# A change to a kernel

A Trainium2 kernel in raw Bass. Each change is traced through the code before it is run; then its result is given, and at the end why.

## The inputs

From the reference program:

~~~python
D_MODEL = 1024
BATCH = 1
SEQ = 256
DEPTH = 2
HEAD_DIM = 64
A_HEADS = 8
A_KV = 2
B_HEADS = 8
B_KV = 2
C_HEADS = 16
D_FF = 2816
GRID_W = 64
Q_BLOCK = 128
WINDOW = 128
NA_KH = 8
NA_KW = 16
ROPE_THETA = 10000.0
EPS = 1e-6
EVEN_IN = (A_HEADS + 2 * A_KV + B_HEADS + 2 * B_KV) * HEAD_DIM
EVEN_OUT = (A_HEADS + B_HEADS) * HEAD_DIM
ODD_IN = 3 * C_HEADS * HEAD_DIM
ODD_OUT = C_HEADS * HEAD_DIM
NEG_INF = -1e30
DEPTH_2 = 1
N_META = 16
BLK = 128
META_BLK = BLK
MLA_HEADS = 6
MLA_Q_RANK = 256
MLA_KV_RANK = 128
MLA_NOPE = 64
MLA_ROPE = 32
MLA_V = 64
DIFF_HEADS = 4
DIFF_QK = 32
DIFF_V = 2 * DIFF_QK
SWA_HEADS = 6
SWA_KV_HEADS = 2
SWA_HD = 64
REL_BUCKETS = 32
REL_MAX_DIST = 128
N_BIAS_HEADS = DIFF_HEADS + SWA_HEADS
D_FF_2 = -(-(8 * D_MODEL) // (3 * 256)) * 256
NEG_INF_2 = -1e30
D_IN = sum(IN_WIDTHS)
IN_OFFSETS = tuple(sum(IN_WIDTHS[:i + 1]) for i in range(len(IN_WIDTHS) - 1))
D_MIX = MLA_HEADS * MLA_V + DIFF_HEADS * DIFF_V + SWA_HEADS * SWA_HD
def setup_inputs(seed=0):
    out = dict(first_inputs(seed))
    for name, value in second_inputs(seed + 1).items():
        if name != "x":
            out[name + "_2"] = value
    return out
def setup_inputs(seed=0):
    import zlib
    import numpy as np
    out = dict(_drawn_inputs(seed))
    spreads = {}
    factors = {'a_q_norm': 5.744,
     'a_k_norm': 6.304,
     'b_sink': 8.0,
     'c_rel_bias': 2.761,
     'attn_norm_2': 3.943,
     'mla_q_norm_2': 8.0,
     'mla_kv_norm_2': 8.0,
     'diff_lambda_2': 64.0,
     'diff_subln_2': 39.177,
     'swa_sinks_2': 43.236,
     'ffn_norm_2': 4.041,
     'final_norm_2': 8.119}
    for name, (base, spread) in spreads.items():
        noise = np.random.default_rng([zlib.crc32(name.encode()), seed]).standard_normal(out[name].shape)
        drawn = base * np.exp(spread * noise) if base else spread * noise
        out[name] = __import__('jax').numpy.asarray(drawn.astype(out[name].dtype))
    for name, factor in factors.items():
        out[name] = (out[name] * factor).astype(out[name].dtype)
    return out
~~~

## The kernel

This version passes the check below. Parts that the changes do not touch are left out, as marked.

~~~python
import math
from contextlib import ExitStack
import numpy as np
import concourse.bass as bass
from concourse import mybir
F32 = mybir.dt.float32
F32R = mybir.dt.float32r
ACT = mybir.ActivationFunctionType
ALU = mybir.AluOpType
AX = mybir.AxisListType
P = 128
D = 1024
SEQ = 256
TT = SEQ // P
KT = D // P
FF = 2816
FT = FF // P
RING = 6
BLK = 1024
# ... lines 20 to 22 left out
GRID_W = 64
ROWS = SEQ // GRID_W
KH, KW = 8, 16
META = 16
KEYS2 = SEQ + META
KEY_AT = (0, P + META)
META_AT = P
SEEN = (P + META, KEYS2)
# ... lines 31 to 33 left out
N_BIAS = 10
REACH = KEYS2 - 1
NB_DIST = REACH + SEQ + 1
# ... lines 37 to 54 left out
M_DK, M_DV, M_SK, M_SV, M_CKV, M_KR, M_KRR, M_TMP1, M_TMP2, M_V, M_SQ, M_ROT = (
    0, 256, 512, 640, 768, 896, 928, 1056, 1088, 1120, 1504, 1632)
MWORK = 2144
MROWS = 64
# ... lines 59 to 108 left out
def constants():
    parts = constant_parts()
# ... lines 111 to 160 left out
N_PB = 4
ALL_UNITS = EVEN_U + ODD_U + SECOND_U
SECOND_PAIRS = [SECOND_U[i:i + 2] for i in range(0, len(SECOND_U), 2)]
# ... lines 164 to 198 left out
def build(nc, a, out):
    ctx = ExitStack()
    with ctx:
# ... lines 202 to 237 left out
        dist_dram = nc.dram_tensor("dist_dram", [N_BIAS, 2, NB_DIST], F32, kind="Internal").ap()
        near_dram = nc.dram_tensor("near_dram", [16, GRID_W, 2 * ROWS - 1, GRID_W], F32, kind="Internal").ap()
        far_dram = nc.dram_tensor("far_dram", [N_BIAS, SEQ, KEYS2], F32, kind="Internal").ap()
        gu = ctx.enter_context(nc.psum_tensor("gu", [P, 2, 2, 512], F32))
# ... lines 242 to 306 left out
        gain_rows_loaded, gain_turned, gain_ready = sem("gain_rows_loaded"), sem("gain_turned"), sem("gain_ready")
        gains_loaded, ones_set = sem("gains_loaded"), sem("ones_set")
        bias_loaded = [sem(f"bias_loaded{i}") for i in range(N_BT)]
        x_loaded, consts_loaded, stored, dist_stored = sem("x_loaded"), sem("consts_loaded"), sem("stored"), sem("dist_stored")
        hi_done, lo_done, block_used = sem("hi_done"), sem("lo_done"), sem("block_used")
        squares, pool_step, rstd_ready, xn_ready = sem("squares"), sem("pool_step"), sem("rstd_ready"), sem("xn_ready")
        x_turned, h_hi, h_split, x_updated = sem("x_turned"), sem("h_hi"), sem("h_split"), sem("x_updated")
# ... lines 314 to 327 left out
        proj_ready, head_sums, head_rstd, prep_done = sem("proj_ready"), sem("head_sums"), sem("head_rstd"), sem("prep_done")
        meta_ready, job_done, job_copied = sem("meta_ready"), sem("job_done"), sem("job_copied")
        meta_exchanged = sem("meta_exchanged")
# ... lines 331 to 361 left out
        MIX = {
# ... lines 363 to 384 left out
        def _(sp):
            def load(n, slot, src, width):
# ... lines 387 to 389 left out
                sp.dma_start(dst, src).then_inc(loaded[slot], 16)
            def ffn_loads(n0, gate, up, down):
# ... lines 392 to 397 left out
                def rows(n, slot, f):
                    src = down[bass.ds(f * P, P), :].rearrange("p (k c) -> p k c", k=1)
# ... lines 400 to 402 left out
                first = 0
                if n0 == 0:
# ... lines 405 to 408 left out
                    first = 1
# ... lines 410 to 418 left out
            for t in range(TT):
                sp.dma_start(x_rows[:, t, :], a["x"][0, t * P:(t + 1) * P, :]).then_inc(x_loaded, 16)
            for step in PLAN:
                if step[0] == "ffn":
                    ffn_loads(FIRST[step[1]], *FFN_W[step[2]])
                if step[0] == "mix":
                    w_in, groups, w_out, _, _ = MIX[step[2]]
# ... lines 426 to 477 left out
        def _(pool):
# ... lines 479 to 483 left out
            def sum_inner_squares():
# ... lines 485 to 491 left out
                nc.gpsimd.tensor_tensor(acc[:, 0:SEQ], acc[:, 0:SEQ], acc[:, SEQ:2 * SEQ], ALU.add).then_inc(inner_added, 1)
# ... lines 493 to 515 left out
            def rows_rstd(done, count, rows, c, sem_out):
                pool.wait_ge(done, count)
# ... lines 518 to 524 left out
            def scale_latents():
# ... lines 526 to 536 left out
                nc.gpsimd.tensor_scalar(v, v, hrstd[0:MROWS, 4:5], None, ALU.mult).then_inc(latent_scaled, 1)
# ... lines 538 to 562 left out
            def axial_keys():
                pool.wait_ge(tables_ready, 1)
                pool.wait_ge(prep_done, 1)
                pool.wait_ge(proj_ready, 2)
                pool.wait_ge(head_rstd, 1)
                parts = lambda z: z.rearrange("p (h a c) -> p h a c", h=2, a=2)
# ... lines 569 to 595 left out
            def expand_biases():
# ... lines 597 to 599 left out
                for at, key, n in ((KEY_AT[0], 0, P), (KEY_AT[1], P, P), (META_AT, -META, META)):
                    table_at = 0 if at == META_AT else NB_DIST
                    src = bass.AP(dist_dram.tensor, table_at + REACH + key, [[2 * NB_DIST, N_BIAS], [-1, SEQ], [1, n]])
                    pool.dma_start(far_dram[:, :, at:at + n], src).then_inc(expanded, 16)
            def near_table():
                pool.wait_ge(x_updated, 4 * INDEX[2] + 4)
                n_rows = 2 * ROWS - 1
                for r in range(n_rows):
                    src = bass.AP(a["c_rel_bias"].tensor, (KH - ROWS + r) * 31 + KW - 1, [[15 * 31, 16], [-1, GRID_W], [1, GRID_W]])
                    pool.dma_start(near_dram[:, :, r, :], src).then_inc(near_gathered, 16)
                pool.wait_ge(near_gathered, 16 * n_rows)
                halves_of = [near_rows[GRID_W * i:GRID_W * (i + 1)].rearrange("p h r c -> p h (r c)") for i in range(2)]
                for g in range(2):
# ... lines 613 to 620 left out
                    for r in range(0, 4 * n_rows, 2):
                        nc.gpsimd.tensor_tensor(rows[:, r:r + 2], rows[:, r:r + 2], mask, ALU.add).then_inc(near_masked, 1)
# ... lines 623 to 629 left out
            def load_constants():
                pool.dma_start(const[:, P:], a["const"][:, P:N_CONST]).then_inc(consts_loaded, 16)
                for dst, src in [(k_gain, a["a_k_norm"][0]), (sub_gain, a["diff_subln_2"][0]),
                                 (sinks[:, 0:8], a["b_sink"][0]), (sinks[:, 8:14], a["swa_sinks_2"][0]),
                                 (lam_in, a["diff_lambda_2"][0].rearrange("a b -> (a b)"))]:
                    pool.dma_start(dst, src[None, :].broadcast_to([P, src.shape[0]])).then_inc(consts_loaded, 16)
                for dst, src in [(meta_x[0:META, :], a["meta_tokens_2"]), (onehot[:, 0:NB_DIST], a["onehot"][:, 0:NB_DIST]),
                                 (far_mask, a["onehot"][0:N_BIAS, NB_DIST:]), (onehot[:, NB_DIST:], a["rel_bias_2"])]:
                    pool.dma_start(dst, src).then_inc(consts_loaded, 16)
                g = a["mla_q_norm_2"][0].rearrange("(k z c) -> k z c", c=1, z=P)
                for dst, src in [(cq_gain_col[:, 0:1], g[0]), (cq_gain_col[:, 1:2], g[1]),
                                 (ckv_gain_col, a["mla_kv_norm_2"][0].rearrange("(z c) -> z c", c=1))]:
                    pool.dma_start(dst, src).then_inc(consts_loaded, 16)
# ... lines 643 to 661 left out
            def load_biases(b0, n):
                pool.wait_ge(expanded, 16 * 3)
                pool.wait_ge(near_stored, 64)
                for b in range(b0, b0 + n):
                    if b >= N_BT:
                        pool.wait_ge(max_ready, LAST_OF_BIAS[b - N_BT] + 1)
                    for i in range(2):
                        if b < 16:
                            dst = bias_t[GRID_W * i:GRID_W * (i + 1), b % N_BT, :, 0:SEQ]
                            src = bass.AP(near_dram.tensor, (b * GRID_W * (2 * ROWS - 1) + ROWS - 1 - i) * GRID_W,
                                          [[(2 * ROWS - 1) * GRID_W, GRID_W], [-2 * GRID_W, TT], [1, SEQ]])
                        else:
                            dst = bias_t[:, b % N_BT, i, 0:SEEN[i]]
                            head = b - 16 if b < 16 + DIFF_H else DIFF_H + SWA_ORDER[b - 16 - DIFF_H]
                            src = far_dram[head, i * P:(i + 1) * P, 0:SEEN[i]]
                        pool.dma_start(dst, src).then_inc(bias_loaded[b % N_BT], 16)
            nc.gpsimd.memset(minus_half, -0.5)
            nc.gpsimd.memset(ones, 1.0).then_inc(ones_set, 1)
            chain(nc.gpsimd.memset(meta_t[:, KT * 4 * META:].bitcast(F32), 0.0))
            for step in PLAN:
# ... lines 682 to 706 left out
                if step[0] == "mix" and step[2] == "second":
# ... lines 708 to 710 left out
                    head_norm(8, 4, 5, 128, MROWS)
# ... lines 712 to 719 left out
            chain(nc.gpsimd.tensor_scalar(mean_sq[:, c + 1:c + 2], last_means[:, 0:1], last_means[:, 1:2], EPS, ALU.add, ALU.add))
            power(rstd[:, c + 1:c + 2], mean_sq[:, c + 1:c + 2]).then_inc(out_rstd, 1)
        @block.scalar
        def _(act):
            def split_hi(n, slot, loads, w=BLK, first=False):
                act.wait_ge(loaded[slot], 16 * loads)
                if not first:
                    act.wait_ge(block_used, n - RING + 1)
                nc.scalar.activation(w_hi[:, slot, 0:w], w_raw[:, slot, 0:w], ACT.Copy).then_inc(hi_done, 1)
            def split_any(n):
                if n < BLOCKS:
                    split_hi(n, n % RING, loads_of(n), WIDTH_OF[n], n < RING)
            def norm(j):
                i, g = INDEX[j], GAIN_COL[j]
                if j == 0:
# ... lines 735 to 753 stand in the diff
                    act.wait_ge(gain_ready, 3)
                for b in range(4):
                    act.wait_ge(x_updated, 4 * i + b + 1)
                    for k in (2 * b, 2 * b + 1):
                        nc.scalar.activation(act_t[:, k, 0:SEQ], x[:, k, :], ACT.Copy, scale=gain_t[:, g + k:g + k + 1]).then_inc(h_hi, 1)
# ... lines 759 to 769 left out
            def meta_to_hi():
                act.wait_ge(meta_turned, 1)
                src = y[:, 2, 0:KT * META].rearrange("p (k c) -> p k c", k=KT)
                for d in range(2):
                    ins = nc.scalar.activation(meta_v[:, :, d, d, :], src, ACT.Copy)
# ... lines 775 to 800 left out
            def ffn(n0, tile0):
                copy_half(n0, 0, 0)
                copy_half(n0 + 1, 0, 1)
                split_any(n0 + 5)
# ... lines 805 to 808 left out
                split_any(n0 + 6)
                copy_half(n0 + 2, 1, 0)
                split_any(n0 + 7)
                tanh(tile0 + 1, 1)
                copy_half(n0 + 3, 1, 1)
                split_any(n0 + 8)
                hidden_to_hi(tile0 + 1, None, 1)
                split_any(n0 + 9)
# ... lines 817 to 820 left out
                        def split(c):
                            split_hi(base + c, (n0 + 3 * b + c) % RING, i + loads_of(n0 + 3 * b + c))
# ... lines 823 to 833 left out
                split_any(n - 2)
                tanh(tile0 + FT - 2, 0)
                copy_half(n - 7, 0, 1)
                split_any(n - 1)
                hidden_to_hi(tile0 + FT - 2, n - 6, 0)
                split_any(n)
                copy_half(n - 5, 1, 0)
                split_any(n + 1)
# ... lines 842 to 864 left out
            def copy_probs(un):
                act.wait_ge(probs_turned, un.t + 1)
                if un.u >= SECOND_U[0].u:
                    first = un if un.diff or un.t % 2 == 0 else ALL_UNITS[un.u - 1]
                    act.wait_ge(pv_done, first.t)
# ... lines 870 to 885 left out
            def odd_attention(n):
                for j in range(-2, PAIRS):
                    if j >= 1:
                        finish_unit(ODD_U[2 * j - 1])
                    if j < PAIRS - 2:
                        split_any(n)
                    if j == PAIRS - 1:
                        split_any(n)
# ... lines 894 to 900 left out
                    if j < PAIRS - 2:
                        split_any(n + 1)
# ... lines 903 to 905 left out
            def latent_copy(step):
# ... lines 907 to 924 left out
                else:
                    ins = nc.scalar.activation(mwork[0:MROWS, M_V:M_V + MLA_H * HD], bank[0:MROWS, 0:MLA_H * HD], ACT.Copy)
                ins.then_inc(latent_copied, 1)
            def exchange(c0, w, src):
                nc.scalar.activation(mwork[32:MROWS, c0:c0 + w], src[0:32, :], ACT.Copy)
                return nc.scalar.activation(mwork[0:32, c0:c0 + w], src[32:MROWS, :], ACT.Copy)
            def second_mix(n0):
                t0 = RSTD_COL[7]
                over_rms = [rstd[:, t0 + t:t0 + t + 1] for t in range(TT)]
                used = MIX["second"][4]
                def split(m):
                    split_any(n0 + AHEAD + m)
# ... lines 937 to 939 left out
                exchange(M_DK, 512, y[:, 1, :]).then_inc(meta_exchanged, 1)
# ... lines 941 to 943 left out
                ins.then_inc(proj_ready, 1)
# ... lines 945 to 956 left out
                for j, pair in enumerate(SECOND_PAIRS):
                    if j:
                        for un in SECOND_PAIRS[j - 1]:
                            if un.t is not None:
# ... lines 961 to 970 stand in the diff
                        act.wait_ge(block_used, n0 + 12)
                        exchange(M_SK, 256, gu[:, 0, 1, 0:256]).then_inc(meta_exchanged, 1)
                        for t in range(TT):
                            ins = nc.scalar.activation(wcol(t, S_SK, 256), gu[:, 1, 1, t * SEQ:(t + 1) * SEQ], ACT.Copy, scale=over_rms[t])
                        ins.then_inc(proj_ready, 1)
# ... lines 976 to 980 left out
                    for step in {4: (0, 1, 2), 5: (7, 8), 6: (10, 11, 12)}.get(j, ()):
# ... lines 982 to 995 left out
                    if j == 1:
                        act.wait_ge(proj_ready, used + 2)
                        for c0, w, s0, to in ((S_CQ, 256, 0, q_latent), (S_CKV, P, 2, kv_latent)):
# ... lines 999 to 1005 stand in the diff
                        split(9 + 2 * j)
                    for step in {4: (3, 5), 5: (9,)}.get(j, ()):
                        latent_copy(step)
# ... lines 1009 to 1012 left out
            def even_mix(n0):
                t0 = RSTD_COL[1]
                over_rms = [rstd[:, t0 + t:t0 + t + 1] for t in range(TT)]
                split_any(n0 + AHEAD)
                meta_to_hi()
                split_any(n0 + AHEAD + 1)
# ... lines 1019 to 1022 left out
                ins.then_inc(proj_ready, 1)
                act.wait_ge(even_row_made, 1)
                nc.scalar.activation(row6, y[:, 0, 0:SEQ], ACT.Copy).then_inc(even_row_copied, 1)
                split_any(n0 + AHEAD + 2)
                act.wait_ge(lam_sums, 1)
                nc.scalar.activation(lam_e, lam_s, ACT.Exp).then_inc(lam_exp, 1)
                split_any(n0 + AHEAD + 3)
# ... lines 1030 to 1032 left out
                ins.then_inc(proj_ready, 1)
# ... lines 1034 to 1041 left out
                def split(c):
                    split_any(n0 + AHEAD + 4 + c)
# ... lines 1044 to 1050 left out
                act.wait_ge(proj_ready, 2)
# ... lines 1052 to 1074 left out
                for k in range(1, KT - 2):
                    split_any(n0 + AHEAD + 12 + k)
            def mix(kind, n0):
# ... lines 1078 to 1083 left out
                _, groups, _, units, g0 = MIX[kind]
# ... lines 1085 to 1087 left out
                for j, (c0, w) in enumerate(groups):
                    for c in range(4):
                        split_any(n)
# ... lines 1091 to 1097 left out
                    ins.then_inc(proj_ready, 1)
# ... lines 1099 to 1102 left out
                for k in range(KT - 3):
                    split_any(n)
# ... lines 1105 to 1111 left out
            for at, src in ((6, a["final_norm"]), (7, a["ffn_norm_2"][0]), (8, a["attn_norm_2"][0])):
                act.dma_start(gain_rows[KT * at:KT * (at + 1), :], src.rearrange("(k p) -> k p", p=P)).then_inc(gains_loaded, 16)
            act.wait_ge(ones_set, 1)
            nc.scalar.activation(small[:, 223:224], ones[:, 0:1], ACT.Copy)
            for step in PLAN:
                if step[0] == "norm":
                    norm(step[1])
                    if step[1] > 0:
                        for n in range(BLOCKS_BEFORE[INDEX[step[1]]] + AHEAD - 2, BLOCKS_BEFORE[INDEX[step[1]]] + AHEAD):
                            split_any(n)
# ... lines 1122 to 1127 left out
        def _(dve):
# ... lines 1129 to 1133 left out
            def split_lo(n, slot, w=BLK):
                dve.wait_ge(hi_done, n + 1)
                nc.vector.tensor_tensor(w_lo[:, slot, 0:w], w_raw[:, slot, 0:w], w_hi[:, slot, 0:w].bitcast(F32),
                                        ALU.subtract).then_inc(lo_done, 1)
            def split_any(n):
                if n < BLOCKS:
                    split_lo(n, n % RING, WIDTH_OF[n])
            def gain_columns():
                dve.wait_ge(gain_turned, 1)
                nc.vector.tensor_copy(gain_t[:, 0:2 * KT], gu[:, 1, 1, 0:2 * KT]).then_inc(gain_ready, 1)
            def other_gains():
                dve.wait_ge(gain_turned, 2)
                nc.vector.tensor_copy(gain_t[:, 2 * KT:9 * KT], y[:, 3, 2 * KT:9 * KT]).then_inc(gain_ready, 1)
                dve.wait_ge(gain_ready, 2)
                g6, g7 = KT * GAIN_AT[6], KT * GAIN_AT[7]
                nc.vector.tensor_tensor(gain_t[:, 9 * KT:10 * KT], gain_t[:, g6:g6 + KT], gain_t[:, g7:g7 + KT], ALU.mult).then_inc(gain_ready, 1)
            def to_x(version, b, scale):
# ... lines 1151 to 1153 left out
                else:
# ... lines 1155 to 1158 left out
                    src = mixed({2: "even", 5: "odd", 7: "second"}.get(version, "ffn"), b)
                    if version == 7 and b == 0:
                        dve.wait_ge(x_scaled, 2)
                    ins = nc.vector.scalar_tensor_tensor(out=x_bank(b), in0=src, scalar=scale, in1=x_bank(b), op0=ALU.mult, op1=ALU.add)
                ins.then_inc(x_updated, 1)
            def to_lo(j, b):
                i, g = INDEX[j], GAIN_COL[j]
                for k in (2 * b, 2 * b + 1):
                    dve.wait_ge(h_hi, 8 * i + k + 1)
# ... lines 1168 to 1186 stand in the diff
                to_lo(j, 0)
                to_x(i, 2, scale)
                to_lo(j, 1)
# ... lines 1190 to 1192 left out
            def add_squares(j):
                i, acc = INDEX[j], sq_acc[:, 0, :]
                dve.wait_ge(squares, 4 * i - 2)
                chain(nc.vector.tensor_tensor(acc, x_sq[:, 0, :], x_sq[:, 1, :], ALU.add))
                dve.wait_ge(squares, 4 * i - 1)
                chain(nc.vector.tensor_tensor(acc, acc, x_sq[:, 2, :], ALU.add))
                dve.wait_ge(squares, 4 * i)
                chain(nc.vector.tensor_tensor(acc, acc, x_sq[:, 3, :], ALU.add))
                nc.vector.tensor_tensor(acc[:, 0:SEQ], acc[:, 0:SEQ], acc[:, SEQ:2 * SEQ], ALU.add).then_inc(sums_added, 1)
            def mean_of(j):
                dve.wait_ge(sums_made, INDEX[j])
                c = RSTD_COL[j]
                if j == 7:
                    c6 = RSTD_COL[INNER]
                    nc.vector.tensor_scalar(mean_sq[:, c6:c6 + TT], y[:, 0, 0:TT], 1.0 / D, EPS, ALU.mult, ALU.add)
                    ins = nc.vector.tensor_scalar(mean_sq[:, c:c + TT], y[:, 0, TT:2 * TT], 1.0 / D, None, ALU.mult)
                else:
                    ins = nc.vector.tensor_scalar(mean_sq[:, c:c + TT], y[:, 0, 0:TT], 1.0 / D, EPS, ALU.mult, ALU.add)
# ... lines 1211 to 1223 left out
            def meta_to_lo():
                dve.wait_ge(meta_hi, 1)
                src = y[:, 2, 0:KT * META].rearrange("p (k c) -> p k c", k=KT)
                for d in range(2):
                    ins = nc.vector.tensor_tensor(meta_v[:, :, d, 1 - d, :], src, meta_v[:, :, d, d, :].bitcast(F32), ALU.subtract)
# ... lines 1229 to 1242 left out
            def add_half(tile, b, w):
                dve.wait_ge(half_copied, tile * 2 + (w + 1))
                nc.vector.tensor_tensor(sums[:, b, w, :], gu[:, b, w, 0:SEQ], halves[:, b, w, :], ALU.add).then_inc(gu_summed, 1)
# ... lines 1246 to 1248 left out
            def gate(tile, b):
                dve.wait_ge(tanh_done, tile + 1)
                nc.vector.scalar_tensor_tensor(out=gated[:, b, :], in0=tanhs[:, b, :], scalar=1.0, in1=sums[:, b, 0, :],
                                               op0=ALU.add, op1=ALU.mult).then_inc(gated_ready, 1)
# ... lines 1253 to 1262 left out
            def ffn(n0, tile0):
# ... lines 1264 to 1276 left out
                split_lo(n0 + 5, (n0 + 5) % RING)
# ... lines 1278 to 1319 left out
            def head_sums_of(c0, n, s0):
                sums_v = hsum[:, s0:s0 + TT * n].rearrange("p (t h) -> p t h", t=TT)
                nc.vector.tensor_reduce(sums_v, heads_of(c0, n), AX.X, ALU.add).then_inc(head_sums, 1)
# ... lines 1323 to 1328 left out
            def even_groups(n0):
                def split(i):
                    split_any(n0 + AHEAD + i)
# ... lines 1332 to 1339 left out
                def turn_query(c):
# ... lines 1341 to 1349 left out
                    nc.vector.tensor_tensor(qt[:, (c + 4) % 8, :], work[:, 0, E_Q1:E_Q1 + SEQ], work[:, 0, E_Q2:E_Q2 + SEQ],
                                            ALU.add).then_inc(q_ready, 1)
# ... lines 1352 to 1354 left out
                dve.wait_ge(proj_ready, 1)
# ... lines 1356 to 1397 left out
            def turn_rot(i):
# ... lines 1399 to 1404 left out
                nc.vector.tensor_tensor(qt[0:rows, 8 + i, :], tmp[:, 0:SEQ], tmp[:, SEQ:], ALU.add).then_inc(rot_copied, 1)
            def copy_second_probs(j):
                first, un = SECOND_PAIRS[j]
# ... lines 1408 to 1410 left out
                dve.wait_ge(pv_done, first.t)
                nc.vector.tensor_copy(prob_t[:, un.t % 2, 0:2 * SEQ], y[:, turn_bank(un), :]).then_inc(probs_t_ready, 1)
            def second_mix(n0):
# ... lines 1414 to 1429 stand in the diff
                dve.wait_ge(rows_copied, 1)
                chunk_out(0, n0)
                split(4)
# ... lines 1433 to 1484 left out
            def scores(un):
# ... lines 1486 to 1492 left out
                src = gu[:, un.u % 2, 0, :]
                if un.bias is None and not un.mask:
                    chain(nc.vector.tensor_reduce(neg_max[:, b, :], src.rearrange("p (t c) -> p t c", t=TT), AX.X, ALU.max, negate=True))
# ... lines 1496 to 1503 left out
                for t in range(TT):
                    w = width_of(un, t)
                    ins = nc.vector.tensor_tensor_reduce(out=prob[:, b, t, 0:w], in0=src[:, score_cols(un, t)], in1=added[:, t, 0:w], scale=1.0, scalar=-3e38,
                                                         op0=ALU.add, op1=ALU.max, accum_out=neg_max[:, b, t:t + 1])
# ... lines 1508 to 1513 left out
            def normalise(un):
                b = un.u % N_PB
                dve.wait_ge(exp_ready, un.u + 1)
                if un.sink is not None:
                    chain(nc.vector.tensor_tensor(p_sum[:, b, :], p_sum[:, b, :], e_sink[:, b, :], ALU.add))
# ... lines 1519 to 1546 left out
            def odd_attention(n0, n):
                dve.wait_ge(odd_row_copied, 1)
                for j in range(-2, PAIRS):
# ... lines 1550 to 1562 left out
                    if j < PAIRS - 2:
                        to_heads(2 * j + 5, n0)
                        split_any(n + 1)
# ... lines 1566 to 1569 left out
            def diff_sums():
# ... lines 1571 to 1575 left out
                nc.vector.tensor_reduce(hsum[:, 8:16].rearrange("p (t h) -> p t h", t=TT), tmp, AX.X, ALU.add).then_inc(head_sums, 1)
# ... lines 1577 to 1591 left out
            def sinks_lambda_distances():
# ... lines 1593 to 1596 left out
                nc.vector.tensor_reduce(lam_s, lam_prod.rearrange("p (a c) -> p a c", a=2), AX.X, ALU.add).then_inc(lam_sums, 1)
                dve.wait_ge(dist_done, 1)
                for c0, c1, bank in ((0, 512, 3), (512, NB_DIST, 1)):
                    nc.vector.tensor_copy(dist_bias[:, 0, c0:c1], y[0:N_BIAS, bank, 0:c1 - c0])
                    ins = nc.vector.tensor_tensor(dist_bias[:, 1, c0:c1], y[0:N_BIAS, bank, 0:c1 - c0], far_mask[:, c0:c1], ALU.add)
                ins.then_inc(dist_ready, 1)
            def finish_lambda():
                dve.wait_ge(lam_exp, 1)
                chain(nc.vector.tensor_tensor(lam, lam_e[:, 1:2], lam_e[:, 0:1], ALU.subtract))
                chain(nc.vector.tensor_scalar(lam, lam, -LAM_INIT, None, ALU.add))
            def mix(kind, n0):
                _, groups, _, units, _ = MIX[kind]
# ... lines 1609 to 1613 left out
                if kind == "odd":
                    for b in range(n0 + AHEAD, n):
                        split_any(b)
# ... lines 1617 to 1622 left out
                for k in range(KT - 3):
                    split_any(n)
# ... lines 1625 to 1629 left out
            for step in PLAN:
                if step[0] in ("ffn", "mix"):
                    next_n = FIRST[step[1] + (2 if step[0] == "mix" else 1)] + AHEAD if step[1] < 10 else BLOCKS
                if step[0] == "norm":
# ... lines 1634 to 1637 left out
                    if j == 0:
                        for n in range(2, AHEAD - 1):
                            split_lo(n, n)
                        for b in range(4):
                            to_x(0, b, scale)
                        split_lo(AHEAD - 1, AHEAD - 1)
                    else:
                        split_any(next_n - 2)
                    if j > 0 and j in MEANS_AT_ONCE:
                        mean_of(j)
                    if j > 0:
                        split_any(next_n - 1)
                if step[0] == "ffn":
                    ffn(FIRST[step[1]], FT * step[2])
                    scale = 0.5
                if step[0] == "mix":
                    mix(step[2], FIRST[step[1]])
                    scale = 1.0
# ... lines 1656 to 1664 stand in the diff
                pe.wait_ge(gain_rows_loaded, 16)
                nc.tensor.transpose(gu[:, 1, 1, 0:2 * KT], gain_rows[0:2 * KT, :], ident[0:2 * KT, 0:2 * KT]).then_inc(gain_turned, 1)
                pe.wait_ge(x_loaded, 16 * TT)
                for b in range(4):
# ... lines 1669 to 1677 left out
            def column_sums(j):
                pe.wait_ge(sums_added, INDEX[j])
                if j == 7:
                    pe.wait_ge(inner_added, 1)
                for s in range(2 if j == 7 else 1):
                    for t in range(TT):
                        ins = nc.tensor.matmul(y[:, 0, s * TT + t:s * TT + t + 1], sq_acc[:, s, t * P:(t + 1) * P],
                                               ones[:, 0:1], start=True, stop=True)
                ins.then_inc(sums_made, 1)
            def first_tile(n, j):
                i = INDEX[j]
                for k in range(KT):
                    pe.wait_ge(h_split, 8 * i + k + 1)
                    for w in range(2):
# ... lines 1692 to 1695 left out
                        parts = [(w_hi, 2 * SEQ), (w_lo, SEQ)]
                        if k == KT - 1:
                            parts.reverse()
                        for q, (part, width) in enumerate(parts):
# ... lines 1700 to 1703 left out
            def opening_tile():
                def high(w, ks):
                    pe.wait_ge(hi_done, w + 1)
                    for k in ks:
                        pe.wait_ge(h_split, k + 1)
                        nc.tensor.matmul(gu[:, 0, w, :], w_hi[:, w, k * P:(k + 1) * P], act_t[:, k, :], start=(k == 0), stop=False)
                def low(w, ks):
                    pe.wait_ge(lo_done, w + 1)
                    for k in ks:
                        ins = nc.tensor.matmul(gu[:, 0, w, 0:SEQ], w_lo[:, w, k * P:(k + 1) * P], act_t[:, k, 0:SEQ], start=False, stop=(k == KT - 1))
                    if k == KT - 1:
# ... lines 1715 to 1726 stand in the diff
                    pe.wait_ge(lo_done, n + w + 1)
                    if not isinstance(tile, int) or tile >= 2:
                        pe.wait_ge(gu_summed, tile * 2 + (w - 3))
                    for k in range(KT):
# ... lines 1731 to 1733 left out
                        parts = [(w_hi, 2 * SEQ), (w_lo, SEQ)]
                        if k == KT - 1:
                            parts.reverse()
                        for i, (part, width) in enumerate(parts):
# ... lines 1738 to 1740 left out
            def cols_block(n, slot, rhs_hi, rhs_lo, first):
                s = slot % RING
                pe.wait_ge(lo_done, n + 1)
                for b in range(4):
                    for c in range(2):
                        cols = slice((2 * b + c) * P, (2 * b + c + 1) * P)
                        for i, (part, rhs) in enumerate(((w_hi, rhs_hi), (w_hi, rhs_lo), (w_lo, rhs_hi))):
                            ins = nc.tensor.matmul(y[:, b, c * SEQ:(c + 1) * SEQ], part[:, s, cols], rhs,
                                                   start=(first and c == 0 and i == 0), stop=False, skip_group_check=True)
# ... lines 1750 to 1770 left out
            def last_cols(n, parts, order, done, kind="ffn"):
                waited = []
                for f, b in order:
                    rhs_hi, rhs_lo = parts[f]
                    s = (n + f) % RING
                    if f not in waited:
                        done(f)
                        pe.wait_ge(lo_done, n + f + 1)
                        waited.append(f)
                    last = f == len(parts) - 1
# ... lines 1781 to 1789 left out
            def last_rows(n, parts, done):
                for t in range(TT):
                    tok = slice(t * P, (t + 1) * P)
                    for f, (lhs_hi, lhs_lo) in enumerate(parts):
                        s = (n + f) % RING
                        if t == 0:
                            done(f)
                            pe.wait_ge(lo_done, n + f + 1)
                        last = f == len(parts) - 1
# ... lines 1799 to 1804 left out
                for f, (lhs_hi, lhs_lo) in enumerate(parts):
                    s = (n + f) % RING
                    for i, (lhs, part) in enumerate(((lhs_hi, w_hi), (lhs_hi, w_lo), (lhs_lo, w_hi))):
                        ins = nc.tensor.matmul(y[:, 3, :], lhs[:, P:2 * P], part[:, s, 512:1024],
                                               start=False, stop=(f == len(parts) - 1 and i == 2), skip_group_check=True)
# ... lines 1810 to 1826 left out
            def ffn(n0, tile0, j):
# ... lines 1828 to 1845 left out
                if j > 0:
                    column_sums(j)
# ... lines 1848 to 1856 left out
                if j == 0:
                    pe.wait_ge(gain_ready, 2)
                if rows:
                    add_x()
                down(n0 + 6, n0 + 6, tile0, 0, first=True)
# ... lines 1862 to 1873 left out
                parts = [(hid_t[:, h, 0, :], hid_t[:, h, 1, :]) for h in (1, 0, 2)]
                done = lambda f: pe.wait_ge(hidden_split, tile0 + FT - 3 + f + 1)
                if rows:
                    last_rows(n - 3, parts, done)
                else:
                    last_cols(n - 3, parts, [(f, b) for b in range(3) for f in range(2)] + [(2, b) for b in range(3)] + [(f, 3) for f in range(3)], done)
            def project(kind, n0, j):
                _, groups, _, _, g0 = MIX[kind]
                for g, (c0, w) in enumerate(groups):
                    if g >= 2:
                        pe.wait_ge(proj_ready, g0 + g - 1)
                    for q in range(4):
# ... lines 1886 to 1899 left out
                        if (g, q) == (0, 2):
                            column_sums(j)
# ... lines 1902 to 1908 left out
            def second_rows(n0, first, blocks, w, tokens, metas, free=()):
# ... lines 1910 to 1912 left out
                for q in range(blocks):
                    n = n0 + first + q
                    s = n % RING
                    pe.wait_ge(lo_done, n + 1)
                    for kk in range(per):
                        k = per * q + kk
                        if first == 0:
                            pe.wait_ge(h_split, 8 * INDEX[7] + k + 1)
                        for t in range(TT):
                            hi = act_t[:, k, t * P:(t + 1) * P]
                            lo = act_t[:, k, SEQ + t * P:SEQ + (t + 1) * P]
                            dst, fresh = tokens[t]
# ... lines 1925 to 1932 stand in the diff
                        for dst, fresh, c0 in metas:
                            for i, part in enumerate((w_hi, w_lo)):
                                ins = nc.tensor.matmul(dst, both, part[:, s, kk * w + c0:kk * w + c0 + dst.shape[1]],
# ... lines 1936 to 1938 left out
            def second_chunk(c, n0):
                n = n0 + CHUNK_BLOCK[c]
                s = n % RING
                pe.wait_ge(lo_done, n + 1)
                if c == 1:
                    pe.wait_ge(proj_ready, MIX["second"][4] + 1)
# ... lines 1945 to 1951 stand in the diff
                    cols = slice(k * P, (k + 1) * P)
                    hi, lo = act_t[:, k, 0:SEQ], act_t[:, k, SEQ:]
                    for i, (part, rhs) in enumerate(((w_hi, hi), (w_hi, lo), (w_lo, hi))):
# ... lines 1955 to 1989 left out
            def second_turn(j):
# ... lines 1991 to 1996 left out
                for t in range(TT):
                    if units[0].diff:
                        src = prob[:, units[0].u % N_PB, t, META_AT:META_AT + META]
                        dst = y[0:META, 1 - turn_bank(units[0]), t * P:(t + 1) * P]
                    else:
                        both = meta_prob[:, META_PROB[units[0].u], :, :, :].rearrange("p h t c -> p (h t c)")
                        src = both[:, t * META:(t + 3) * META]
                        dst = y[0:3 * META, turn_bank(units[t]), 3 * P:4 * P]
                    ins = nc.tensor.transpose(dst, src, ident)
# ... lines 2006 to 2074 left out
            def odd_chunk(c, n0):
# ... lines 2076 to 2078 left out
                if c < 2:
                    pe.wait_ge(proj_ready, MIX["odd"][4] + c + 1)
# ... lines 2081 to 2216 left out
            def even_mix(n0):
                pair = lambda j: EVEN_U[2 * j:2 * j + 2]
                def scores_of(j):
                    pe.wait_ge(proj_ready, 2)
# ... lines 2221 to 2288 left out
            def second_mix(n0):
                used = MIX["second"][4]
                pe.wait_ge(meta_split, 1)
                for q in second_rows(n0, 0, 4, 512, [(gu[:, 0, t, :], True) for t in range(TT)], [(y[0:MROWS, 1, :], True, 0)]):
# ... lines 2293 to 2301 left out
                pe.wait_ge(proj_ready, used + 1)
                pe.wait_ge(meta_ready, 1)
                for c in range(2):
                    second_keys(y[:, 2 + c, :], S_DK + P * c, M_DK + P * c).then_inc(k_turned, 1)
                second_chunk(1, n0)
                second_scores(0)
# ... lines 2308 to 2314 stand in the diff
                        second_values(j - 1)
                    if j < 2:
                        next(latents)
                    if j == 2:
# ... lines 2319 to 2335 stand in the diff
                        next(latents)
                    if j == 1:
                        next(keys)
# ... lines 2339 to 2342 left out
                    for step in {4: (3, 4, 5), 5: (9,)}.get(j, ()):
# ... lines 2344 to 2364 left out
            def mix(kind, n0, j):
# ... lines 2366 to 2373 left out
                order = OUT_ORDER[kind]
                for i in range(KT - 2):
                    half_block(n, kind, i, (2, 3))
# ... lines 2377 to 2384 stand in the diff
                if step[0] == "ffn":
                    ffn(FIRST[step[1]], FT * step[2], j)
                if step[0] == "mix":
# ... lines 2388 to 2407 left out
~~~

## The check

Each version is built for the chip and then run in the instruction-level simulator with its race detector on. The run must end, and the outputs must be finite and agree with the reference within bounds. A version can fail by a data race, a semaphore race, a deadlock, NaN or inf, wrong values, a read of memory that it has not written, or a refusal by the build. The simulator fills memory that was never written with NaN and refuses most reads of bytes that still belong to an earlier tile. The race detector takes semaphore waits and drains, with what follows from them, as order. Queue order serves between TensorE's matmuls and transposes, except in the row-tile case below; on another engine it does not order a compute instruction's write after an earlier compute instruction's read, whatever the distance. It also counts as data races, when nothing orders them, two engines on one PSUM bank and 32-partition quadrant, reads included; two matmuls from different row tiles of one tiling mode into one bank and quadrant; and two Pool instructions in which different Q7 cores both read or both write the same 16 partitions, the cores being counted from each operand's start partition. A wait on an engine's compute instruction covers its earlier compute instructions. Most reads of SBUF or PSUM bytes last written under another tensor's name are refused, padding included.

## Change 1, to the kernel above

~~~diff
--- before.py
+++ after.py
@@ -735,19 +735,23 @@
                     c = RSTD_COL[0]
                     def squares_of(t):
                         nc.scalar.activation(xn[:, t, :], x_rows[:, t, :], ACT.Square, accum_out=sq_sum[:, c + t:c + t + 1]).then_inc(row_squares, 1)
-                    act.wait_ge(x_loaded, 16 * TT)
-                    squares_of(0)
-                    act.wait_ge(gain_ready, 1)
-                    for b in range(4):
+                    def gained(b):
                         act.wait_ge(x_turned, b + 1)
                         for e in range(2):
                             k = 2 * b + e
                             nc.scalar.activation(act_t[:, k, 0:SEQ], y[:, b, e * SEQ:(e + 1) * SEQ], ACT.Copy, scale=gain_t[:, g + k:g + k + 1]).then_inc(h_hi, 1)
-                        if b in (1, 2):
-                            split_any(b - 1)
+                    act.wait_ge(gain_ready, 1)
+                    gained(0)
+                    gained(1)
+                    split_any(0)
+                    split_any(1)
+                    gained(2)
+                    gained(3)
                     for n in range(2, AHEAD - 1):
                         split_any(n)
-                    squares_of(1)
+                    act.wait_ge(x_loaded, 16 * TT)
+                    for t in range(TT):
+                        squares_of(t)
                     split_any(AHEAD - 1)
                     return
                 if j == 1:
@@ -961,10 +965,10 @@
                                 finish_unit(un)
                     if j == 1:
                         act.wait_ge(block_used, n0 + 10)
-                        exchange(M_CKV, 96, gu[:, 0, 1, 416:512])
+                        exchange(M_CKV, 96, gu[:, 0, 1, 416:512]).then_inc(meta_exchanged, 1)
                         exchange(M_CKV + 96, 64, gu[:, 1, 1, 416:480]).then_inc(meta_exchanged, 1)
-                        act.wait_ge(meta_ready, 2)
                         for t in range(TT):
+                            act.wait_ge(meta_ready, 2 + t)
                             ins = nc.scalar.activation(wcol(t, S_CQ, 416), gu[:, t, 1, 0:416], ACT.Copy, scale=over_rms[t])
                         ins.then_inc(proj_ready, 1)
                     if j == 2:
@@ -999,7 +1003,7 @@
                             for t in range(TT):
                                 ins = nc.scalar.activation(to[:, t * w:(t + 1) * w], wcol(t, c0, w), ACT.Square, accum_out=hsum[:, s0 + t:s0 + t + 1])
                             ins.then_inc(head_sums, 1)
-                        act.wait_ge(meta_ready, 2)
+                        act.wait_ge(meta_ready, 3)
                         nc.scalar.activation(mwork[0:MROWS, M_SQ:M_SQ + P], mwork[0:MROWS, M_CKV:M_CKV + P], ACT.Square,
                                              accum_out=hsum[0:MROWS, 4:5]).then_inc(head_sums, 1)
                     if j < 3:
@@ -1168,19 +1172,21 @@
                     nc.vector.scalar_tensor_tensor(out=act_t[:, k, SEQ:], in0=x[:, k, :], scalar=gain_t[:, g + k:g + k + 1],
                                                    in1=act_t[:, k, 0:SEQ].bitcast(F32), op0=ALU.mult, op1=ALU.subtract).then_inc(h_split, 1)
             def opening_lo(b):
-                dve.wait_ge(h_hi, 2 * b + 2)
                 for e in range(2):
                     k = 2 * b + e
+                    dve.wait_ge(h_hi, 2 * b + 2)
                     nc.vector.scalar_tensor_tensor(out=act_t[:, k, SEQ:], in0=y[:, b, e * SEQ:(e + 1) * SEQ],
                                                    scalar=gain_t[:, GAIN_COL[0] + k:GAIN_COL[0] + k + 1],
                                                    in1=act_t[:, k, 0:SEQ].bitcast(F32), op0=ALU.mult, op1=ALU.subtract).then_inc(h_split, 1)
             def boundary(j, scale):
                 i = INDEX[j]
                 if j == 0:
-                    for b in range(4):
-                        opening_lo(b)
-                        if b in (1, 2):
-                            split_lo(b - 1, b - 1)
+                    opening_lo(0)
+                    opening_lo(1)
+                    split_lo(0, 0)
+                    opening_lo(2)
+                    opening_lo(3)
+                    split_lo(1, 1)
                     return
                 to_x(i, 0, scale)
                 to_x(i, 1, scale)
@@ -1414,16 +1420,15 @@
                 def split(m):
                     split_any(n0 + AHEAD + m)
                 def add_metas(i):
-                    dve.wait_ge(meta_exchanged, i + 1)
-                    parts = [[(M_DK, 512, y[:, 1, :])], [(M_CKV, 96, gu[:, 0, 1, 416:512]), (M_CKV + 96, 64, gu[:, 1, 1, 416:480])],
-                             [(M_SK, 256, gu[:, 0, 1, 0:256])]][i]
-                    for c0, w, src in parts:
+                    parts = [[(1, M_DK, 512, y[:, 1, :])], [(2, M_CKV, 96, gu[:, 0, 1, 416:512]), (3, M_CKV + 96, 64, gu[:, 1, 1, 416:480])],
+                             [(4, M_SK, 256, gu[:, 0, 1, 0:256])]][i]
+                    for done, c0, w, src in parts:
+                        dve.wait_ge(meta_exchanged, done)
                         z = mwork[0:MROWS, c0:c0 + w]
-                        ins = nc.vector.tensor_tensor(z, src[0:MROWS, :], z, ALU.add)
-                    ins.then_inc(meta_ready, 1)
-                for m in range(2):
-                    split(m)
+                        nc.vector.tensor_tensor(z, src[0:MROWS, :], z, ALU.add).then_inc(meta_ready, 1)
+                split(0)
                 mean_of(7)
+                split(1)
                 split(2)
                 add_metas(0)
                 split(3)
@@ -1656,9 +1661,8 @@
             final_norm()
         @block.tensor
         def _(pe):
-            def busy_start():
-                pe.wait_ge(ones_set, 1)
-                for _ in range(10):
+            def busy(n):
+                for _ in range(n):
                     nc.tensor.matmul(gu[:, 1, 0, 0:P], ones, ones, start=True, stop=True)
             def first_transposes():
                 pe.wait_ge(ident_loaded, 16)
@@ -1715,12 +1719,11 @@
                         ins.then_inc(block_used, 1)
                 high(0, range(0, 4))
                 low(0, range(0, 4))
-                high(0, range(4, 6))
-                high(1, range(0, 6))
-                low(1, range(0, 6))
-                for w in range(2):
-                    high(w, range(6, KT))
-                    low(w, range(4 if w == 0 else 6, KT))
+                high(1, range(0, 4))
+                high(0, range(4, KT))
+                high(1, range(4, KT))
+                low(0, range(4, KT))
+                low(1, range(0, KT))
             def gate_up(n, slot, tile, b, between=None, at=0):
                 for w in range(2):
                     s = (slot + w) % RING
@@ -1925,8 +1928,8 @@
                             for i, (lhs, part) in enumerate(((hi, w_hi), (hi, w_lo), (lo, w_hi))):
                                 ins = nc.tensor.matmul(dst, lhs, part[:, s, kk * w:(kk + 1) * w],
                                                        start=(fresh and k == 0 and i == 0), stop=(k == KT - 1 and i == 2), skip_group_check=True)
-                    if first == 0 and q == 3:
-                        column_sums(7)
+                        if first == 0 and k == KT - 2:
+                            column_sums(7)
                     for kk in range(per):
                         k = per * q + kk
                         both = meta_t[:, k * 4 * META:k * 4 * META + MROWS]
@@ -1945,7 +1948,7 @@
                 if c == 2:
                     pe.wait_ge(proj_ready, MIX["second"][4] + 3)
                 if c == 3:
-                    pe.wait_ge(meta_ready, 3)
+                    pe.wait_ge(meta_ready, 4)
                 if c == 4:
                     pe.wait_ge(k_copied, 3)
                 for k in range(KT):
@@ -2308,7 +2311,7 @@
                 latents = second_rows(n0, 6, 4, 416, [(gu[:, t, 1, 0:416], True) for t in range(TT)],
                                       [(gu[0:MROWS, 0, 1, 416:512], False, 256), (gu[0:MROWS, 1, 1, 416:480], False, 352)], [(chunk_ready, 2)])
                 keys = second_rows(n0, 10, 2, 256, [(gu[:, 1, 1, t * SEQ:(t + 1) * SEQ], t == 0) for t in range(TT)],
-                                   [(gu[0:MROWS, 0, 1, 0:256], True, 0)], [(proj_ready, used + 2), (meta_ready, 2)])
+                                   [(gu[0:MROWS, 0, 1, 0:256], True, 0)], [(proj_ready, used + 2), (meta_ready, 3)])
                 next(latents)
                 for j in range(len(SECOND_PAIRS)):
                     if j:
@@ -2319,17 +2322,17 @@
                         next(keys)
                     if j == 3:
                         pe.wait_ge(proj_ready, used + 3)
-                        pe.wait_ge(meta_ready, 3)
+                        pe.wait_ge(meta_ready, 4)
                         pe.wait_ge(chunk_ready, 3)
                         second_keys(gu[:, 1, 1, :], S_SK, M_SK).then_inc(k_turned, 1)
                         second_chunk(3, n0)
-                    for step in {4: (0, 1, 2), 5: (6, 7), 6: (10, 11)}.get(j, ()):
+                    for step in {4: (0, 1), 5: (6, 7), 6: (10, 11)}.get(j, ()):
                         latent(step)
                     if j == 7:
                         half_block(n0 + IN2_BLOCKS, "second", 2, (0, 1))
                     if j + 1 < len(SECOND_PAIRS):
                         second_scores(j + 1)
-                    for step in {5: (8,), 6: (12,)}.get(j, ()):
+                    for step in {4: (2,), 5: (8,), 6: (12,)}.get(j, ()):
                         latent(step)
                     second_turn(j)
                     if j == 0:
@@ -2377,8 +2380,10 @@
                 last = [out_pair(kind, k) for k in order[KT - 2:]]
                 last_cols(n + KT - 2, [(z[:, 0:SEQ], z[:, SEQ:]) for z in last],
                           [(f, b) for b in range(4) for f in range(2)], lambda f: out_ready(kind, KT - 2 + f), kind)
-            busy_start()
+            pe.wait_ge(ones_set, 1)
+            busy(14)
             first_transposes()
+            busy(6)
             for step in PLAN:
                 if step[0] == "norm":
                     j = step[1]
~~~

### Trace

1. Diff inventory, in order.
 - ACT `norm(0)`: `gained(0)`, `gained(1)`, splits 0 and 1, `gained(2)`, `gained(3)`, splits up to AHEAD-2, then both squares (`y`, `act_t`, `xn`, `sq_sum`; `h_hi`, `hi_done`, `row_squares`).
 - ACT second mix: one more `meta_exchanged` increment; the copy of `gu[:, t, 1, 0:416]` waits `meta_ready` 2+t; the latent square waits 3.
 - DVE `opening_lo`: wait repeated inside its loop. `boundary(0)`: `split_lo(1)` goes last.
 - DVE `add_metas`: one wait and one increment per part. `mean_of(7)` goes before `split(1)`.
 - PE: `busy(14)`, `busy(6)` on `gu[:, 1, 0, 0:P]`; a new order in `opening_tile`; `column_sums(7)` after k=6; `meta_ready` thresholds 3→4 and 2→3; `latent(2)` after `second_scores(5)`.

2. Opening, ACT and DVE. ACT reads `y[:, b]` after `x_turned >= b+1`, and `h_hi` becomes 2, 4, 6, 8 as b advances. DVE reads the same bank only after `dve.wait_ge(h_hi, 2 * b + 2)`, when both ACT reads of that bank are complete. At b=0 ACT may go on to bank 1 while DVE reads bank 0: separate banks. At b=3 the wait is 8, the final count. Repeating the wait for e=1 changes nothing. No bank is shared at one time.

3. Can the opening block itself? ACT splits 0 and 1 wait only for `loaded`, since n < RING gives `first=True`. `gained(2)` needs `x_turned` 3, from transposes that wait on `x_loaded`. DVE `split_lo(0)` needs `hi_done` 1, which ACT reaches after `gained(1)`; `opening_lo(2)` needs `h_hi` 6, which follows splits 0 and 1. `split_lo(1)` needs `hi_done` 2, already reached. Neither engine waits on a later instruction of the other.

4. The squares. The removed early wait `act.wait_ge(x_loaded, 16 * TT)` goes with `squares_of(0)`, and reappears directly before the new loop. Both column writes keep the order t=0, 1, so `row_squares` 1 still means t=0. `gained` reads no `x_rows`; its own `x_turned` wait covers its source. The consumer lines are left out; a count wait there keeps its meaning.

5. PE `opening_tile`. high(0, 0..3) runs at h_split 1..4 and starts bank (0,0) at k=0. low(0, 0..3) needs `lo_done` 1. high(1, 0..3) needs `hi_done` 2 and starts bank (0,1) at k=0. Then come high(0, 4..7), high(1, 4..7), low(0, 4..7), low(1, 0..7). Each (w, k) pair appears once for high and once for low: 8 and 8 per w. The first matmul in each bank is the k=0 high with `start`, so no later start clears a bank in progress. DVE delivers `h_split` 8 before `split_lo(1)`, and PE asks for `lo_done` 2 last.

6. Does a reader get `gu[:, 0, 0]` too early? `block_used` rises only where `if k == KT - 1`, in low. low(0, 0..3) ends with k=3 and gives nothing. low(0, 4..7) gives count 1, and by then all high(0) are issued ahead of it. The Trainium skill states that matmuls start and complete in program order, so count 1 covers bank (0,0). low(1) gives count 2, while a reader of bank (0,0) is on another bank.

7. Busy matmuls. `pe.wait_ge(ones_set, 1)` precedes the first. They write bank (1,0); the gain transpose writes bank (1,1), which DVE reads, and the opening writes (0,0) and (0,1). The second batch of 6 may overlap the DVE read of (1,1) but not in one bank. It is complete before later PE writes of (1,0), by order. Operands are unchanged: SBUF in, PSUM out.

8. Meta counts. ACT increments `meta_exchanged`: 1 for M_DK; 2 for M_CKV 768..863; 3 for 864..927; 4 for M_SK. `add_metas` waits 1; 2, 3; 4, and yields `meta_ready` 1; 2, 3; 4. Every increment comes from one engine, so no other increment can meet a wait. `exchange` returns its second activation, and a wait on it covers the first on ACT.

9. Is there a bank conflict in the split version? After exchange one, DVE reads bank (0,1) while ACT reads bank (1,1) for exchange two: different banks. DVE reads (1,1) only at `meta_exchanged` 3, after that exchange. ACT copies t=0 from (0,1) only at `meta_ready` 2, when DVE has left it. ACT copies t=1 from (1,1) at 3, when the second add is complete. The t=0 copy may overlap the DVE read of (1,1), again separate banks.

10. Readers of `meta_ready`. The latent square reads columns 768..895, spanning both adds, and waits 3. `keys` overwrites banks (0,1) and (1,1), and lists 3 with proj_ready used+2. `second_chunk(3)` and the j == 3 keys wait 4. The first keys wait 1, unchanged. Pool's waits around `head_norm(8, 4, 5, ...)` and `scale_latents` are left out; no verdict rests on them.

11. `column_sums(7)` earlier. It writes `y[:, 0, 0:4]` with `start=True`. Who still reads y banks? At k=6 PE has waited for `h_split` 8i+7, from `to_lo(7, 3)`. The printed head of `boundary` runs `to_x` 0, 1, `to_lo` 0, `to_x` 2, `to_lo` 1; `to_lo(j, 3)` itself reads x bank 3, updated first since ACT's `h_hi` for b=3 waits `x_updated` 4i+4. So all four `to_x` have left y. The open accumulations are in `gu[:, 0, t]` and `y[:, 1]`, not y bank 0. Per-block trips: per=2, k=2q+kk, so k=6 occurs once, at q=3, kk=0.

12. Does `mean_of(7)` before `split(1)` close a cycle? ffn's `split_any(n0 + 5)` implies AHEAD is 5. PE needs at most `lo_done` n0+4 for q=3, and blocks n0..n0+4 were split before the mix. So `sums_made` does not need `split(1)` = block n0+6. `sums_added` and `inner_added` come from printed code that needs no k=7 matmul. DVE then goes on to splits 1, 2; ACT's splits wait `block_used`, not the mean.

13. `latent(2)` after `second_scores(5)`. Would those scores need latent 2? Sliding-window keys are turned at j == 3, just before `second_scores(4)`, and 4 diff heads with two units each fill pairs 0..3; six window heads then take pairs 4..6 and the latent heads start at 7. Pair 5 is a window pair. Would ACT block at `latent_copy(2)` before releasing what `second_scores(5)` needs? The copies of 2, 8 and 12 stand in the same ACT dictionary, and PE already issues 8 after scores(6) and 12 after scores(7); release of the score bank belongs to DVE's maxima. The PE order of latents stays 0..12. The bodies of `latent` and `second_scores` are left out, so this is the least visible place.

14. Weighing: every new count matches its producer and moved reads keep their bank order. The riskiest new access is ACT's t=0 copy of bank (0,1) beside DVE's pending second add; that add reads bank (1,1), and `act.wait_ge(meta_ready, 2 + t)` puts the copy behind the first add, which reads bank (0,1). The residual risk is the moved `latent(2)` and an unseen stale `meta_ready` wait. The forecast is that the version passes.

Verdict before the run: it passes the check (chance of passing: 87 in 100).

### Result

The version passed the check. It also gave the right result on a Trainium2 chip.

## Why change 1 passed

A near version failed with a data race:

~~~text
PsumBankConflict: PSUM bank conflict (core 0): DVE READ(y) and the earlier Activation READ(y) both use PSUM bank 4, partitions 0-31, and nothing orders them: the earlier instruction is Activation instruction #10 and engine DVE is only synchronized with Activation instructions through #9.
Prior Instruction I-950 : ACT Activation out=[dt.float32r@sb_act_t_set+512:[[4096, 128], [1, 256]]] in=[dt.float32@y_set+256:[[2048, 128], [1, 256]], 0, dt.float32@sb_gain_t_set+1:[[80, 128], [1, 1]], 0] func=ActivationFunctionType.Copy  update:S[h_hi]++1
[cut]
~~~

From that version to this one:

~~~diff
--- before.py
+++ after.py
@@ -1175,5 +1175,5 @@
                 for e in range(2):
                     k = 2 * b + e
-                    dve.wait_ge(h_hi, k + 1)
+                    dve.wait_ge(h_hi, 2 * b + 2)
                     nc.vector.scalar_tensor_tensor(out=act_t[:, k, SEQ:], in0=y[:, b, e * SEQ:(e + 1) * SEQ],
                                                    scalar=gain_t[:, GAIN_COL[0] + k:GAIN_COL[0] + k + 1],
~~~

The easiest place to break is `opening_lo`, where DVE and ACT both read `y[:, b]`. `gained(b)` makes two ACT reads of that bank, one for each half, and each increments `h_hi`. They have ended only at `h_hi` 2b+2. The line `dve.wait_ge(h_hi, 2 * b + 2)` makes DVE wait for both halves, even for k=2b.

The near version had `dve.wait_ge(h_hi, k + 1)`. At k=0 that waits for 1, so ACT's k=1 read is unordered. The message names exactly this read: `y_set+256`, gain column 1, output `act_t_set+512`, PSUM bank 4 (`y` bank 0, behind the four banks of `gu`). DVE was synchronized only through ACT #9, and the read is #10. The DVE side is likely the k=0 `scalar_tensor_tensor`; the printed message does not show it.

The halves use disjoint columns. The rule is stated by the check and by the Trainium skill's PSUM page: two engines on one bank and quadrant conflict, reads included. In the `before` code the same wait stood once, ahead of the loop. ACT's reads of the next bank may overlap, since that is another bank. The near version on a chip: not run.

The trace in hindsight. The forecast was right. Step 2 decided it: it quoted the 2b+2 wait and saw that both ACT reads of the bank are complete. Step 14 ranked the `meta_ready` copy as riskiest, while the near run broke at step 2's place.

Step 12 says "`sums_added` and `inner_added` come from printed code that needs no k=7 matmul". The body of `sum_inner_squares` before its last add is left out, as are the producers of `squares`, so the printed lines do not show this. Its AHEAD of 5 is inferred. Step 13 rests on the left-out bodies of `latent` and `second_scores`, and step 10 leaves Pool's waits open. The pass settles these doubts for the checker, and the correct chip run agrees.

To carry over. When a wait between two engines that read one PSUM bank and 32-partition quadrant is moved into a loop or refined per half, check that its count covers every access of the other engine to that bank and quadrant that nothing else orders, not only the half consumed.
